# A change to a kernel

A Trainium2 kernel in raw Bass. Each change is traced through the code before it is run; then its result is given, and at the end why.

## The inputs

From the reference program:

~~~python
D_MODEL = 1024
BATCH = 1
SEQ = 1024
DEPTH = 1
DEC_BATCH = 8
DEC_SEQ = 8
PAST_LEN = 1024
PAGE_SIZE = 128
N_HEADS = 16
HEAD_DIM = 64
N_KV_HEADS = 4
GQA_GROUP = N_HEADS // N_KV_HEADS
WINDOW = 128
ATTN_BLOCK = WINDOW
Q_DIM = N_HEADS * HEAD_DIM
KV_DIM = N_KV_HEADS * HEAD_DIM
N_BUCKETS = 32
MAX_EXACT = N_BUCKETS // 2
MAX_DISTANCE = 128
D_CONV = D_MODEL
CONV_WIDTH = 31
N_GROUPS = 4
EXPERTS_PER_GROUP = 8
N_EXPERTS = N_GROUPS * EXPERTS_PER_GROUP
TOP_K = 2
D_EXPERT = 256
MOE_BLOCK = 128
EPS = 1e-6
IN_DIM = 2 * D_CONV + Q_DIM + 2 * KV_DIM + 2 * D_MODEL
SPLITS = [D_CONV, 2 * D_CONV, 2 * D_CONV + Q_DIM, 2 * D_CONV + Q_DIM + KV_DIM,
          2 * D_CONV + Q_DIM + 2 * KV_DIM, 2 * D_CONV + Q_DIM + 2 * KV_DIM + D_MODEL]
kernel_name = "hybrid_conformer_swa_hmoe_step"
_drawn_inputs = setup_inputs
def setup_inputs(seed: int = 0) -> dict:
    key = jax.random.key(seed)
    ks = jax.random.split(key, 28)
    def nrm(k, shape, scale):
        return jax.random.normal(k, shape, jnp.float32) * scale
    return {
        "x_prompt": nrm(ks[0], (BATCH, SEQ, D_MODEL), 1.0),
        "x_sample": nrm(ks[1], (DEC_BATCH, DEC_SEQ, D_MODEL), 1.0),
        "state_conv": nrm(ks[2], (DEC_BATCH, CONV_WIDTH - 1, D_CONV), 0.5),
        "cache_k": nrm(ks[3], (DEC_BATCH, WINDOW, N_KV_HEADS, HEAD_DIM), 1.0),
        "cache_v": nrm(ks[4], (DEC_BATCH, WINDOW, N_KV_HEADS, HEAD_DIM), 1.0),
        "norm_attn_g": 1.0 + nrm(ks[5], (D_MODEL,), 0.05),
        "w_in": nrm(ks[6], (D_MODEL, IN_DIM), D_MODEL ** -0.5),
        "q_norm_g": 1.0 + nrm(ks[7], (HEAD_DIM,), 0.05),
        "k_norm_g": 1.0 + nrm(ks[8], (HEAD_DIM,), 0.05),
        "rel_bias": nrm(ks[9], (N_BUCKETS, N_HEADS), 0.5),
        "attn_sinks": nrm(ks[10], (N_HEADS,), 0.5),
        "w_dw": nrm(ks[11], (CONV_WIDTH, D_CONV), CONV_WIDTH ** -0.5),
        "b_dw": nrm(ks[12], (D_CONV,), 0.02),
        "conv_ln_g": 1.0 + nrm(ks[13], (D_CONV,), 0.05),
        "conv_ln_b": nrm(ks[14], (D_CONV,), 0.02),
        "w_conv_out": nrm(ks[15], (D_CONV, D_MODEL), D_CONV ** -0.5),
        "b_conv_out": nrm(ks[16], (D_MODEL,), 0.02),
        "w_attn_out": nrm(ks[17], (Q_DIM, D_MODEL), Q_DIM ** -0.5),
        "w_out": nrm(ks[18], (D_MODEL, D_MODEL), D_MODEL ** -0.5),
        "norm_ffn_g": 1.0 + nrm(ks[19], (D_MODEL,), 0.05),
        "w_grp": nrm(ks[20], (D_MODEL, N_GROUPS), D_MODEL ** -0.5),
        "b_grp": nrm(ks[21], (N_GROUPS,), 0.01),
        "w_router": nrm(ks[22], (D_MODEL, N_EXPERTS), D_MODEL ** -0.5),
        "b_router": nrm(ks[23], (N_EXPERTS,), 0.01),
        "w_gate": nrm(ks[24], (N_EXPERTS, D_MODEL, D_EXPERT), D_MODEL ** -0.5),
        "w_up": nrm(ks[25], (N_EXPERTS, D_MODEL, D_EXPERT), D_MODEL ** -0.5),
        "w_down": nrm(ks[26], (N_EXPERTS, D_EXPERT, D_MODEL), D_EXPERT ** -0.5),
    }
def setup_inputs(seed=0):
    import zlib
    import numpy as np
    out = dict(_drawn_inputs(seed))
    spreads = {}
    factors = {'q_norm_g': 2.931,
     'attn_sinks': 7.774,
     'conv_ln_b': 3.376,
     'b_grp': 23.667,
     'b_router': 2.704}
    for name, (base, spread) in spreads.items():
        noise = np.random.default_rng([zlib.crc32(name.encode()), seed]).standard_normal(out[name].shape)
        drawn = base * np.exp(spread * noise) if base else spread * noise
        out[name] = jnp.asarray(drawn.astype(out[name].dtype))
    for name, factor in factors.items():
        out[name] = (out[name] * factor).astype(out[name].dtype)
    return out
~~~

## The kernel

This version passes the check below. Parts that the changes do not touch are left out, as marked.

~~~python
from contextlib import ExitStack
import numpy as np
import concourse.bass as bass
from concourse import mybir
F32 = mybir.dt.float32
F16 = mybir.dt.float16
I32 = mybir.dt.int32
U32 = mybir.dt.uint32
ALU = mybir.AluOpType
ACT = mybir.ActivationFunctionType
AX = mybir.AxisListType
ds = bass.ds
P = 128
D = 1024
KC = D // P
SEQ = 1024
NSEQ, DSEQ = 8, 8
T = SEQ + NSEQ * DSEQ
NT = SEQ // P
TT = NT + 1
TP = TT * P
THIRD = 364
TM = 3 * THIRD
TS = NSEQ * DSEQ
HS = TS // 2
SU = 8
HD, NH, NKV = 64, 16, 4
GQ = NH // NKV
KVW = NKV * HD
QKVW = D + 2 * KVW
WIN = 128
SW = WIN + HS
NB = 32
RW = 383
COPIES = 32
TAPS = 31
HIST = TAPS - 1
SLEN = HIST + DSEQ
GLU_W = HIST + SEQ + NSEQ * SLEN
COL_A, COL_B, COL_Q, COL_GA, COL_GB = 0, D, 2 * D, 2 * D + QKVW, 3 * D + QKVW
IN_DIM = 4 * D + QKVW
NG, EPG = 4, 8
# ... lines 43 to 48 stand in the diff
RP = 8 + NE
EPS = 1e-6
NEG = -1.0e30
S_X, S_W, S_H = 64.0, 128.0, 32.0
UNSCALE = 1.0 / (S_X * S_W)
class OnChip:
    pass
def mm3(pe, out, stat, mov, start, stop):
    pe.matmul(out, stat[0], mov[0], start=start, stop=False)
    pe.matmul(out, stat[0], mov[1], start=False, stop=False)
    return pe.matmul(out, stat[1], mov[0], start=False, stop=stop)
def rows_on_partitions(ap, count, width):
    return bass.AP(tensor=ap.tensor, offset=ap.offset, ap=[[0, count], [1, width]])
def high_weights(g):
    return g.big[:, 0:KC * QKVW // 2].bitcast(F16).rearrange("p (k n) -> p k n", k=KC)
def attention_phase(nc, sem, g, A):
    with ExitStack() as c:
        def sb(name, shape, dt):
            return c.enter_context(nc.sbuf_tensor(name, shape, dt))
        def ps(name, shape, dt):
            return c.enter_context(nc.psum_tensor(name, shape, dt))
        w_h, w_l = high_weights(g), g.w_qkv_l
        lent_h, lent_l = (buf[:].rearrange("p k n -> p (k n)").bitcast(F32) for buf in (g.oT_h, g.oT_l))
        x_in = lent_h[:, 0:4 * D].rearrange("p (a n) -> p a n", a=4)
        xg = lent_l[:, 0:2 * D].rearrange("p (a n) -> p a n", a=2)
# ... lines 74 to 122 left out
        w_high, w_low, sum_done, mean_done, rstd_done, xg_done, xT_done, x_high, xT_free = (
            sem("n_" + n) for n in ("w_high", "w_low", "sum", "mean", "rstd", "xg", "xT", "high", "xT_free"))
# ... lines 125 to 201 left out
        def _(pool):
# ... lines 203 to 218 left out
            for i0 in range(0, P, COPIES):
                pool.dma_start(bias[i0:i0 + COPIES],
                               bass.AP(tensor=A["dist_dram"].tensor, offset=P - 1 - i0,
# ... lines 222 to 230 left out
            for b4 in range(4):
                for r in range(GQ):
                    row = (b4 * GQ + r) * DSEQ
                    for own, first, count in ((0, 0, WIN), (1, WIN + b4 * DSEQ, DSEQ)):
                        pool.dma_start(g.s_bias[row:row + DSEQ, :, first:first + count],
                                       bass.AP(tensor=A["dist_dram"].tensor, offset=r * RW + P - 1 + own * WIN,
                                               ap=[[NH * RW - 1, DSEQ], [GQ * RW, NKV], [1, count]])).then_inc(sbias_ld, 16)
                    pool.dma_start(g.s_nsink[row:row + DSEQ, :],
                                   bass.AP(tensor=A["attn_sinks"].tensor, offset=r,
                                           ap=[[0, DSEQ], [GQ, NKV]]),
                                   allow_slow_non_contiguous=True).then_inc(ssnk_ld, 16)
            with pool.Fori(2, TT) as t:
# ... lines 243 to 246 left out
        def _(act):
# ... lines 248 to 255 left out
            def x_turned(t):
                act.wait_ge(xT_done, t + 1)
# ... lines 258 to 274 left out
            def split_qkv(t):
# ... lines 276 to 279 left out
                for half in range(2):
                    r = slice(half * HD, (half + 1) * HD)
# ... lines 282 to 352 left out
            with act.Fori(1, NT - 1) as t:
# ... lines 354 to 357 left out
        def _(dve):
# ... lines 359 to 361 left out
            dve.tensor_tensor(by_dist[:], psP[0:NH, 0:RW], mask[:], ALU.add).then_inc(dist_done, 1)
            def x_scale(t):
                dve.wait_ge(sum_done, t + 1)
                dve.tensor_scalar(x_ms[:, t:t + 1], x_ss[:, t:t + 1], 1.0 / D, EPS, ALU.mult, ALU.add).then_inc(mean_done, 1)
                dve.wait_ge(rstd_done, t + 1)
                dve.scalar_tensor_tensor(xg[:, t % 2], x_in[:, t % 4], x_rstd[:, t:t + 1], x_gain,
# ... lines 368 to 376 left out
            def mean_squares(t):
                dve.wait_ge(sq_done, t + 1)
                dve.tensor_reduce(ss[:], sq[:].rearrange("p (h d) -> p h d", d=HD), AX.X, ALU.add).then_inc(ss_done, 1)
                dve.wait_ge(ss_done, t + 1)
                dve.tensor_scalar(ms[:], ss[:], 1.0 / HD, EPS, ALU.mult, ALU.add).then_inc(ms_done, 1)
# ... lines 382 to 399 left out
            def split_qkv(t):
# ... lines 401 to 404 left out
                for half in range(2):
                    r = slice(half * HD, (half + 1) * HD)
# ... lines 407 to 411 left out
            def logits(t, grp, lo):
                n, s = 4 * t + grp, grp % 2
                dve.wait_ge(s_done, n + 1)
                dve.scalar_tensor_tensor(prob[:, s, :, lo:], psS[:, s, :, lo:], 1.0 / (S_X * S_X * 8.0),
                                         bias[:, grp * GQ:(grp + 1) * GQ, lo:], op0=ALU.mult,
                                         op1=ALU.add).then_inc(s_free, 1)
# ... lines 418 to 425 left out
            def denominator(t, grp):
# ... lines 427 to 429 left out
                dve.tensor_tensor(dent[:, s], den[:, s], esk[:, s], ALU.add).then_inc(dent_done, 1)
# ... lines 431 to 474 left out
            dve.memset(g.oT_h[:, :, T:TP], 0.0).then_inc(setup_done, 1)
            dve.memset(g.oT_l[:, :, T:TP], 0.0).then_inc(setup_done, 1)
# ... lines 477 to 507 left out
            with dve.Fori(1, NT) as t:
# ... lines 509 to 514 left out
        def _(pe):
# ... lines 516 to 519 left out
            def x_turn(t):
# ... lines 521 to 523 left out
                for k in range(KC):
                    last = pe.transpose(psT[:, k, :], xg[:, t % 2, k * P:(k + 1) * P], g.ident[:])
                last.then_inc(xT_done, 1)
            def early_pieces(t, pair):
                pe.wait_ge(w_low, 2 * pair + 2)
                for nb in range(3):
                    cols = slice(nb * 512, (nb + 1) * 512)
# ... lines 531 to 535 left out
            def half_piece(t, nb, half):
                if half == 0:
                    pe.wait_ge(proj_free, 3 * t + nb)
                cols = slice(nb * 512, (nb + 1) * 512)
# ... lines 540 to 653 left out
            with pe.Fori(1, NT - 1) as t:
# ... lines 655 to 661 left out
def conv_phase(nc, sem, g, A):
    with ExitStack() as c:
        def sb(name, shape, dt):
            return c.enter_context(nc.sbuf_tensor(name, shape, dt))
# ... lines 666 to 672 left out
        th = region[:, 2 * GLU_W:2 * GLU_W + TM]
# ... lines 674 to 724 left out
        def sample_oT(buf, r):
            rows = slice((r % 2) * HD, (r % 2 + 1) * HD)
            return buf[rows, :, SEQ:SEQ + TS].rearrange("d (a g e) n -> d a g e n", a=2, e=2)[:, :, :, r // 2]
# ... lines 728 to 760 left out
        def _(sp):
# ... lines 762 to 765 left out
            sp.sem_inc(w_ld, 16 * W32)
            with sp.Fori(W32, NP) as n:
# ... lines 768 to 771 left out
        def _(pool):
            pool.wait_ge(setup, 1)
            with pool.Fori(0, KC) as k:
# ... lines 775 to 791 left out
        def _(act):
# ... lines 793 to 803 left out
            def first_taps(k, p):
                act.wait_ge(glu_done, 2 * k + 1)
                act.wait_ge(even_done, k)
                act.sem_inc(taps_go, 1)
# ... lines 808 to 811 left out
                act.sem_inc(taps_go, 1)
                act.activation(y_odd, glu[:, p, 1:1 + SEQ], ACT.Copy,
                               scale=taps[:, ds(k, 1), 1:2].rearrange("p a b -> p (a b)")).then_inc(odd_done, 1)
            def sample_taps(k, p):
                act.wait_ge(glu_done, 2 * k + 2)
                act.sem_inc(taps_go, 1)
# ... lines 818 to 903 left out
            with act.Fori(1, KC // 2) as u:
# ... lines 905 to 944 left out
        def _(dve):
            dve.memset(glu[:, :, 0:HIST], 0.0).then_inc(setup, 1)
            dve.memset(ones[:], 1.0 / D).then_inc(setup, 1)
            dve.sem_inc(w_low, W32 - 1)
            dve.sem_inc(glu_free, 2)
# ... lines 950 to 954 left out
            def gated(i):
                dve.wait_ge(ex_mm, 2 * i + 2)
                dve.wait_ge(gb_out, i + 1)
                dve.scalar_tensor_tensor(thirds(gate_b[:]), thirds(gate_b[:]), 1.0, psa[:, :, 0:THIRD], op0=ALU.add,
                                         op1=ALU.mult).then_inc(v_out, 1)
            def chunk(k, p):
# ... lines 961 to 963 left out
                dve.scalar_tensor_tensor(glu[:, p, HIST:HIST + SEQ], th[:, 0:SEQ], 1.0, a_s[:, 0:SEQ],
                                         op0=ALU.add, op1=ALU.mult).then_inc(glu_done, 1)
                seqs = glu[:, p, HIST + SEQ:].rearrange("p (b n) -> p b n", b=NSEQ)
                dve.scalar_tensor_tensor(seqs[:, :, HIST:], th[:, SEQ:T].rearrange("p (b i) -> p b i", b=NSEQ), 1.0,
                                         a_s[:, SEQ:T].rearrange("p (b i) -> p b i", b=NSEQ),
                                         op0=ALU.add, op1=ALU.mult).then_inc(glu_done, 1)
            def sample_operands():
                for a in range(2):
                    rows = slice(a * HD, (a + 1) * HD)
                    dve.wait_ge(s_q_high, a + 1)
                    dve.scalar_tensor_tensor(s_qT_l[rows], ps_q[:, a], g.gq64[0:HD, 0:1], s_qT_h[rows],
                                             op0=ALU.mult, op1=ALU.subtract).then_inc(s_q_low, 1)
                dve.wait_ge(s_kn_high, 2)
                for a in range(2):
                    rows = slice(a * HD, (a + 1) * HD)
                    dve.scalar_tensor_tensor(s_kn_l[rows], ps_k[:, a], S_X, s_kn_h[rows],
# ... lines 980 to 989 left out
            def sample_softmax():
                for grp in range(NKV):
                    dve.wait_ge(s_mm, grp + 1)
                    dve.scalar_tensor_tensor(s_p[:, 2 * grp:2 * grp + 2], ps_s[:, grp % 2], 1.0 / (S_X * S_X * 8.0),
                                             g.s_bias[:, grp:grp + 1].to_broadcast([P, 2, SW]),
                                             op0=ALU.mult, op1=ALU.add).then_inc(s_logit, 1)
# ... lines 996 to 1006 left out
                dve.memset(y[:, :, T:TM], 0.0).then_inc(setup, 1)
# ... lines 1008 to 1010 left out
                dve.tensor_tensor(s_st[:, 5], s_st[:, 3], s_st[:, 4], ALU.add).then_inc(s_stat, 1)
# ... lines 1012 to 1036 left out
            def conv(k, p, u, first=False):
                seqs = glu[:, p, HIST + SEQ:].rearrange("p (b n) -> p b n", b=NSEQ)
                y_p = row(y, k)[:, 0:SEQ]
                y_s = row(y, k)[:, SEQ:T]
# ... lines 1041 to 1043 left out
                for j in range(2, TAPS):
# ... lines 1045 to 1048 left out
                    dve.scalar_tensor_tensor(y_j, glu[:, p, j:j + SEQ], tap, y_j, op0=ALU.mult,
                                             op1=ALU.add).then_inc(tap_done, 1)
# ... lines 1051 to 1061 left out
                dve.tensor_reduce(y_s, prods, AX.X, ALU.add).then_inc(tap_done, 1)
                dve.wait_ge(tap_done, NTAP * k + TAPS - 2)
                dve.tensor_tensor(y_p, y_p, y_odd, ALU.add).then_inc(tap_done, 1)
                dve.wait_ge(tap_done, NTAP * k + NTAP)
                dve.sem_inc(glu_free, 1)
# ... lines 1067 to 1083 left out
            with dve.Fori(1, KC // 2) as u:
# ... lines 1085 to 1101 left out
            dve.tensor_scalar(thirds(var), psb[:, :, 0:THIRD], EPS, None, ALU.add).then_inc(v_done, 1)
# ... lines 1103 to 1109 left out
            dve.tensor_scalar(var, var, -0.5, 1.5, ALU.mult, ALU.add).then_inc(r_done, 1)
# ... lines 1111 to 1113 left out
            def swish_low(k):
                dve.wait_ge(zi, k + 1)
                dve.wait_ge(zt, k + 1)
                dve.scalar_tensor_tensor(row(y, k), slot(work, k), 1.0, slot(work2, k), op0=ALU.add,
# ... lines 1118 to 1139 left out
        def _(pe):
            def product(n, pos, out, done, by_col, some=(0, 1, 2)):
                pe.wait_ge(w_low, n + W32)
                for s in some:
                    cols = slice(s * THIRD, (s + 1) * THIRD)
# ... lines 1145 to 1155 left out
            def half(j):
                return slice(HD * (j // 2), HD * (j // 2) + HD)
# ... lines 1158 to 1165 left out
            def sample_scores():
# ... lines 1167 to 1169 left out
                for grp in range(NKV):
                    r, heads = half(grp), slice(32 * (grp % 2), 32 * (grp % 2) + 32)
# ... lines 1172 to 1196 left out
            def sample_values():
# ... lines 1198 to 1200 left out
                for u in range(SU):
                    grp, h = u // 2, u % 2
                    cols = slice(grp * HD, (grp + 1) * HD)
                    for b4 in range(4):
                        rows = slice(32 * b4, 32 * b4 + 32)
                        mm3(pe, ps_o[rows, u], (s_pT_h[:, u, rows], s_pT_l[:, u, rows]),
                            (s_v_h[:, 4 * h + b4, cols], s_v_l[:, 4 * h + b4, cols]), True, False)
                        last = mm3(pe, ps_o[rows, u], (s_pn_h[:, u, rows], s_pn_l[:, u, rows]),
# ... lines 1209 to 1252 left out
            with pe.Fori(1, KC // 2) as u:
# ... lines 1254 to 1283 left out
def merge_phase(nc, sem, g, A):
    with ExitStack() as c:
        def sb(name, shape, dt):
            return c.enter_context(nc.sbuf_tensor(name, shape, dt))
# ... lines 1288 to 1325 left out
        def _(pool):
            by_chunk = A["gates"].rearrange("(i j) p n -> j p i n", i=2)
            with pool.Fori(0, KC) as j:
# ... lines 1329 to 1337 left out
        def _(act):
            act.sem_inc(out_a, 3)
# ... lines 1340 to 1355 left out
            with act.Fori(0, KC - 2) as j:
# ... lines 1357 to 1360 left out
            with act.Fori(KC - 2, KC) as j:
# ... lines 1362 to 1365 left out
        def _(dve):
            dve.memset(g.mT_h[:, :, TM:TP], 0.0).then_inc(lo, 1)
            dve.memset(g.mT_l[:, :, TM:TP], 0.0).then_inc(lo, 1)
            dve.sem_inc(g_used, 2)
            dve.sem_inc(w_low, 2)
            dve.sem_inc(w_free, 2)
# ... lines 1372 to 1380 left out
            def step(j, s):
# ... lines 1382 to 1384 left out
                dve.scalar_tensor_tensor(slot(u, n), gate_cols(j, 0, s), 1.0, slot(conv, n), op0=ALU.add,
                                         op1=ALU.mult).then_inc(u_done, 1)
                dve.wait_ge(u_done, n + 1)
                dve.scalar_tensor_tensor(slot(m, n), gate_cols(j, 1, s), UNSCALE, slot(u, n), op0=ALU.mult,
                                         op1=ALU.add).then_inc(m_done, 1)
# ... lines 1390 to 1392 left out
            def chunk(j):
# ... lines 1394 to 1397 left out
                dve.sem_inc(g_used, 1)
            with dve.Fori(0, KC - 2) as j:
                low(j)
                chunk(j)
            with dve.Fori(KC - 2, KC) as j:
                chunk(j)
        @block.tensor
        def _(pe):
            with pe.Fori(0, KC) as j:
                with pe.Fori(0, 3) as s:
# ... lines 1408 to 1416 left out
                pe.sem_inc(w_free, 1)
def ffn_phase(nc, sem, g, A):
    with ExitStack() as c:
        def sb(name, shape, dt):
            return c.enter_context(nc.sbuf_tensor(name, shape, dt))
        def ps(name, shape, dt):
            return c.enter_context(nc.psum_tensor(name, shape, dt))
        GU = 2 * DE
        HK = KC // 2
        W_GU, W_DN = KC * GU, 2 * D
        wo_h, wo_l = g.wo_h, g.wo_l
        xnT_f = g.xnT[:].rearrange("p a k n -> p (a k n)").bitcast(F32)
        big_f = g.big[:]
        gu32_a = sb("e_gu32", [P, 2, KC, GU], F32)
        d32_a = sb("e_d32", [P, 2, 2, D], F32)
        gu32 = [gu32_a[:, 0], gu32_a[:, 1]] + [s[:, 0:W_GU].rearrange("p (k n) -> p k n", k=KC) for s in (xnT_f, big_f)]
        d32 = [d32_a[:, 0], d32_a[:, 1]] + [s[:, W_GU:W_GU + W_DN].rearrange("p (k n) -> p k n", k=2)
                                            for s in (xnT_f, big_f)]
        gu = sb("e_gu", [P, 2, 2, KC, GU], F16)
        d = sb("e_d", [P, 2, 2, 2, D], F16)
        gu_h, gu_l, d_h, d_l = gu[:, 0], gu[:, 1], d[:, 0], d[:, 1]
        rest = W_GU + W_DN
        xg = xnT_f[:, rest:rest + 2 * D].rearrange("p (a n) -> p a n", a=2)
        th, sg, hid = (xnT_f[:, rest + 2 * D + i * DE:rest + 2 * D + (i + 1) * DE] for i in range(3))
        hT = xnT_f[:, rest + 2 * D + 3 * DE:rest + 2 * D + 4 * DE].bitcast(F16).rearrange("p (a k n) -> p a k n", a=2, k=2)
        hT_h, hT_l = hT[:, 0], hT[:, 1]
# ... lines 1443 to 1448 stand in the diff
        r_l = sb("o_r_l", [P, KC, RP], F16)
        rb = sb("o_rb", [P, RP], F32)
        hn = sb("o_hn", [P, 2, D], F32)
        y_o = hn
        room = sb("o_room", [P, W_GU + W_DN], F32)
        gu32.append(room[:, 0:W_GU].rearrange("p (k n) -> p k n", k=KC))
        d32.append(room[:, W_GU:].rearrange("p (k n) -> p k n", k=2))
        x_in = room[:, 0:3 * D].rearrange("p (a n) -> p a n", a=3)
        gain = room[:, 3 * D:4 * D]
        hnT_f = room[:, 4 * D:5 * D]
        hnT = hnT_f.bitcast(F16).rearrange("p (a k n) -> p a k n", a=2, k=KC)
        hnT_h, hnT_l = hnT[:, 0], hnT[:, 1]
        small = room[:, 5 * D:]
        lg = small[:, 0:TT * RP].rearrange("p (t n) -> p t n", n=RP)
        oh = small[:, TT * RP:TT * RP + 8 * NE].rearrange("p (k t n) -> p k t n", k=2, n=NE)
        picked = small[:, TT * RP + 8 * NE:TT * RP + 16 * NE].rearrange("p (k t n) -> p k t n", k=2, n=NE)
        em = picked[:, 0].rearrange("p t (g e) -> p t g e", g=NG)
        es = small[:, TT * RP + 16 * NE:TT * RP + 16 * NE + TT * EPG].rearrange("p (t n) -> p t n", n=EPG)
        r32 = hnT_f[:, 0:KC * RP].rearrange("p (k n) -> p k n", k=KC)
        ss = sb("o_ss", [P, 1], F32)
        ms = sb("o_ms", [P, 1], F32)
        rstd = sb("o_rstd", [P, 1], F32)
        iota = sb("r_iota", [P, NE], F32)
        upper = sb("r_upper", [P, P], F32)
# ... lines 1473 to 1476 left out
        gix = sb("r_gix", [P, TT, 8], U32)
# ... lines 1478 to 1481 left out
        eix = sb("r_eix", [P, TT, 8], U32)
# ... lines 1483 to 1486 left out
        prior = sb("r_prior", [P, 2, NE], F16)
# ... lines 1488 to 1491 left out
        base = sb("r_base", [P, 2, TT], F32)
        dest = sb("r_dest", [P, 2, TT], U32)
        pair = sb("r_pair", [P, 2, TT, 2], F32)
        ctl = sb("r_ctl", [1, NBLK + NOV + 1], I32)
        cnt = gain[0:1, 0:5 * NE].rearrange("p (a n) -> p a n", a=5)
        cnt_i = gain[0:1, 5 * NE:6 * NE + 2].bitcast(I32)
        late = gain[0:1, 7 * NE:7 * NE + 4 * NOV].rearrange("p (a n) -> p a n", a=4)
        cmp = hnT_f[0:1, 0:NOV * NE].rearrange("p (b n) -> p b n", b=NOV)
        psH = ps("o_psH", [P, 2, D], F32)
        psT = ps("o_psT", [P, KC, P], F32)
        psM = ps("o_psM", [P, 512], F32)
        psN = ps("o_psN", [P, 512], F32)
        psR = psM[:, 0:TT * NE].rearrange("p (t n) -> p t n", n=NE)
        psC = psH[:, 1, 0:NE]
        psX = psN[:, 0:2 * P].rearrange("p (k n) -> p k n", k=2)
        psL = psN[:, 2 * P:2 * P + RP]
        psG = psH[:, 0].rearrange("p (a n) -> p a n", a=2)
        psY = psH[:, 1]
        r_ld, rb_ld, gain_ld, iota_ld, upper_ld, unused_st = (
            sem("o_" + n) for n in ("r_ld", "rb_ld", "gain_ld", "iota_ld", "upper_ld", "unused_st"))
        x_ld = (sem("o_x_ld0"), sem("o_x_ld1"), sem("o_x_ld2"))
        mm, h_done, sum_done, mean_done, rstd_done, hn_done, hn_st, h_st = (
            sem("o_" + n) for n in ("mm", "h", "sum", "mean", "rstd", "hn", "hn_st", "h_st"))
        T_done, T_high, T_low, l_mm, l_done, r_cut = (
            sem("o_" + n) for n in ("T", "T_high", "T_low", "l_mm", "l", "r_cut"))
        picked_done = sem("r_picked")
# ... lines 1518 to 1523 stand in the diff
        d_ld = tuple(sem("e_d_ld" + n) for n in "abcdx")
        xg_ld = (sem("e_xg_ld0"), sem("e_xg_ld1"))
        y_st = (sem("e_y_st0"), sem("e_y_st1"))
        gu_high, gu_low = (sem("e_gu_high0"), sem("e_gu_high1")), (sem("e_gu_low0"), sem("e_gu_low1"))
        d_high, d_low = sem("e_d_high"), sem("e_d_low")
        xT_done, xT_high, xT_low, gu_mm, th_done, sg_done, hid_done = (
            sem("e_" + n) for n in ("xT", "xT_high", "xT_low", "gu_mm", "th", "sg", "hid"))
        hT_done, hT_high, hT_low, y_mm, y_out = (sem("e_" + n) for n in ("hT", "hT_high", "hT_low", "y_mm", "y_out"))
        idx_done, idx_y_done = sem("e_idx"), sem("e_idx_y")
        block = c.enter_context(nc.Block())
        halves = (slice(0, HK), slice(HK, KC))
        BATCHES = ((0, 4), (4, 7), (7, TT))
        PICKS = (1, 2, 4)
        MARKS = (1, 3, 6)
        def staged(i, v=0):
            if i < 7:
                return ((0, 16), (1, 16), (0, 32), (1, 32), (2, 16), (3, 16), (4, 16))[i]
            f = (i - 7) % 4
            return f, 16 * (v + (i - 7) // 4) + (48 if f < 2 else 32)
        def token(b):
            return pairs.bitcast(U32)[:, ds(b, 1), 0]
        def weight(b):
            return pairs[:, ds(b, 1), 1]
        def rounds(eng):
# ... lines 1548 to 1550 left out
        def _(sp):
# ... lines 1552 to 1556 left out
            def store_h(t):
                sp.wait_ge(h_done, t + 1)
                sp.dma_start(A["y_all"][t * P:(t + 1) * P, :], x_in[:, t % 3]).then_inc(h_st, 16)
# ... lines 1560 to 1566 left out
                    sp.wait_ge(d_low, used)
                sp.dma_start(d32[f], A["w_dn"][b].rearrange("p (k n) -> p k n", k=2)).then_inc(d_ld[f], 16)
            load_x(0)
            sp.dma_start(r32, A["w_rt"]).then_inc(r_ld, 16)
            sp.dma_start(gain, rows_on_partitions(A["norm_ffn_g"], P, D)).then_inc(gain_ld, 16)
            load_x(1)
            sp.dma_start(rb[:], rows_on_partitions(A["b_rt"], P, RP)).then_inc(rb_ld, 16)
            load_x(2)
            sp.dma_start(iota[:], A["c_iota"]).then_inc(iota_ld, 16)
            sp.dma_start(upper[:], A["c_upper"]).then_inc(upper_ld, 16)
            sp.dma_start(A["pair_dram"].rearrange("(p n) a -> p (n a)", p=P), A["c_unused"]).then_inc(unused_st, 16)
            load_expert(0, 0, 0)
            load_expert(1, 1, 0)
            for t in range(TT):
                store_h(t)
                if t + 3 < TT:
                    load_x(t + 3)
                if t == 4:
                    load_expert(2, 0, 1)
                if t == 6:
                    load_expert(3, 1, 2)
            sp.wait_ge(mm, TT)
            load_expert(4, 2, 0)
            load_expert(5, 3, 0)
            by_column = A["pair_dram"].rearrange("(p n) a -> n p a", p=P)
# ... lines 1592 to 1597 stand in the diff
                col = sp.value_load(ctl[0:1, NBLK + i:NBLK + i + 1], min_val=0, max_val=NCOL - 1)
                sp.dma_start(pairs[:, NE + 2 * i + 1], by_column[ds(col, 1)].rearrange("n p a -> (n p) a")).then_inc(late_ld, 16)
            sp.wait_ge(h_st, 16 * TT)
            sp.wait_ge(l_mm, TT)
            load_expert(6, 4, 0)
            for b in range(7, 12):
                load_expert(b, (b - 7) % 4, b - 3 if b > 10 else b - 4)
            def load_any(b, f):
                e = sp.value_load(ctl[0:1, ds(b, 1)], min_val=0, max_val=NE - 1)
                for half in range(2):
                    sp.wait_ge(gu_low[half], b - 3)
                    sp.dma_start(gu32[f][:, halves[half]].rearrange("p k n -> p (k n)"),
                                 A[("w_gu0", "w_gu1")[half]][ds(e, 1)].rearrange("a p n -> (a p) n")).then_inc(gu_ld[f][half], 16)
                sp.wait_ge(d_low, b - 3)
                sp.dma_start(d32[f].rearrange("p k n -> p (k n)"),
                             A["w_dn"][ds(e, 1)].rearrange("a p n -> (a p) n")).then_inc(d_ld[f], 16)
            with sp.Fori(1, few) as v:
                for q in range(4):
                    load_any(4 * v + 8 + q, (q + 1) % 4)
        @block.gpsimd
        def _(pool):
            def root(t):
                pool.wait_ge(mean_done, t + 1)
                pool.wait_ge(hn_done, t)
                pool.tensor_tensor(rstd[:], ms[:], g.neg_half[:, 0:1], ALU.pow).then_inc(rstd_done, 1)
            def store_hn(t):
                pool.wait_ge(hn_done, t + 1)
                pool.wait_ge(hn_st, 16 * t)
                pool.dma_start(A["hn_dram"][t * P:(t + 1) * P, :], hn[:, t % 2]).then_inc(hn_st, 16)
            def scatter_pairs(n):
                pool.wait_ge(slots_done, n + 1)
                for t in range(*BATCHES[n]):
                    rows = P if t < NT else TS
                    for k in range(2):
# ... lines 1632 to 1651 stand in the diff
                pool.sem_inc(scatter_go, 1)
# ... lines 1653 to 1658 stand in the diff
            pool.wait_ge(unused_st, 16)
            for t in range(TT):
                root(t)
                store_hn(t)
                if t == 6:
                    scatter_pairs(0)
            scatter_pairs(1)
            scatter_pairs(2)
            pool.wait_ge(hn_st, 16 * TT)
# ... lines 1668 to 1695 stand in the diff
            def turned(t):
                act.wait_ge(T_done, t + 1)
                act.wait_ge(l_mm, t)
                act.activation(hnT_h, psT[:], ACT.Copy, scale=S_X).then_inc(T_high, 1)
            def squares(t):
                act.wait_ge(h_done, t + 1)
                act.wait_ge(mean_done, t)
                if t > 1:
                    act.wait_ge(hn_st, 16 * (t - 1))
                act.activation(hn[:, t % 2], x_in[:, t % 3], ACT.Square, accum_out=ss[:]).then_inc(sum_done, 1)
            def exps(n):
                a, b = BATCHES[n]
                act.wait_ge(gexp, PICKS[n])
                act.activation(gex[:, a:b], gex[:, a:b], ACT.Exp).then_inc(gexp_out, 1)
                act.wait_ge(eexp, PICKS[n])
                act.activation(ratio[:, a:b], ratio[:, a:b], ACT.Exp).then_inc(eexp_out, 1)
            def cut(load, p, half):
                f, need = load
                act.wait_ge(gu_ld[f][half], need)
                act.activation(gu_h[:, p, halves[half]], gu32[f][:, halves[half]], ACT.Copy,
                               scale=S_W).then_inc(gu_high[half], 1)
            def cut_down(load, p):
                f, need = load
                act.wait_ge(d_ld[f], need)
                act.activation(d_h[:, p], d32[f], ACT.Copy, scale=S_W).then_inc(d_high, 1)
            def rows(b, p):
                act.wait_ge(xT_done, b + 1)
                act.activation(xT_h[:, p], psT[:], ACT.Copy, scale=S_X).then_inc(xT_high, 1)
            def gate(b, p):
                act.wait_ge(gu_mm, b + 1)
                act.wait_ge(sg_done, b)
                act.activation(th, psG[:, p, 0:DE], ACT.Tanh, scale=0.5 * UNSCALE).then_inc(th_done, 1)
            def hidden(b):
                act.wait_ge(hT_done, b + 1)
                act.wait_ge(y_mm, b)
                act.activation(hT_h, psX, ACT.Copy, scale=0.5 * UNSCALE * UNSCALE * S_H).then_inc(hT_high, 1)
# ... lines 1732 to 1738 stand in the diff
                gate(b, p)
                cut(staged(i + 2, v), p, 0)
                if not first or p:
                    result(b - 1, 1 - p, u if p else u - 1, first)
                rows(b + 2, p)
                hidden(b)
                cut(staged(i + 2, v), p, 1)
                if not first or p:
                    cut_down(staged(i + 1, v), 1 - p)
            act.wait_ge(r_ld, 16)
            act.activation(r_h[:], r32, ACT.Copy, scale=S_W).then_inc(r_cut, 1)
            for t in range(TT):
                if t:
                    turned(t - 1)
                squares(t)
                if t == 1:
                    cut(staged(0), 0, 0)
                    cut(staged(0), 0, 1)
                if t == 2:
                    cut_down(staged(0), 0)
                    cut(staged(1), 1, 0)
                if t == 3:
                    cut(staged(1), 1, 1)
                    cut_down(staged(1), 1)
# ... lines 1763 to 1768 left out
            rows(0, 0)
            rows(1, 1)
            for i in range(6):
                body(i, i, 0, i // 2, i < 2)
            few = rounds(act)
            with act.Fori(0, few) as v:
                for i in range(6, 10):
                    body(4 * v + i, i, v, 2 * v + i // 2)
            b, u = 4 * few + 6, 2 * few + 3
# ... lines 1778 to 1780 left out
            cut_down(staged(7, few), 1)
# ... lines 1782 to 1786 left out
        def _(dve):
# ... lines 1788 to 1792 left out
            def residual(t):
                dve.wait_ge(mm, t + 1)
                dve.wait_ge(x_ld[t % 3], 16 * (t // 3 + 1))
                dve.scalar_tensor_tensor(x_in[:, t % 3], psH[:, t % 2], UNSCALE, x_in[:, t % 3], op0=ALU.mult,
                                         op1=ALU.add).then_inc(h_done, 1)
            def mean(t):
                dve.wait_ge(sum_done, t + 1)
                dve.tensor_scalar(ms[:], ss[:], 1.0 / D, EPS, ALU.mult, ALU.add).then_inc(mean_done, 1)
# ... lines 1801 to 1807 left out
            def logits(t):
                dve.wait_ge(l_mm, t + 1)
                dve.scalar_tensor_tensor(lg[:, t], psL, UNSCALE, rb[:], op0=ALU.mult, op1=ALU.add).then_inc(l_done, 1)
            def pick(a, b):
# ... lines 1812 to 1822 left out
                done(dve.tensor_tensor(goh[:, a:b], iota[:, 0:NG].unsqueeze(1).to_broadcast([P, w, NG]),
# ... lines 1824 to 1826 left out
                done(dve.tensor_reduce(es[:, a:b], em[:, 0:w].rearrange("p t g e -> p t e g"), AX.X, ALU.add))
# ... lines 1828 to 1834 left out
            def mark(a, b):
                w, o = b - a, 3 if a == 7 else 0
                done(dve.tensor_copy(eid[:, :, a:b], eix[:, a:b, 0:2].rearrange("p t k -> p k t")))
                done(dve.scalar_tensor_tensor(eid[:, :, a:b], eid[:, :, a:b], float(NG),
                                              gi[:, a:b].unsqueeze(1).to_broadcast([P, 2, w]), op0=ALU.mult, op1=ALU.add))
                for k in range(2):
                    last = dve.tensor_tensor(oh[:, k, o:o + w], iota[:, 0:NE].unsqueeze(1).to_broadcast([P, w, NE]),
                                             eid[:, k, a:b].unsqueeze(2).to_broadcast([P, w, NE]), ALU.is_equal)
                done(last)
                last = dve.tensor_tensor(both[:, a:b], oh[:, 0, o:o + w], oh[:, 1, o:o + w], ALU.add)
# ... lines 1845 to 1848 left out
            def sum_before(n):
                b = BATCHES[n][0]
                dve.wait_ge(both_done, MARKS[n - 1])
                done(dve.tensor_reduce(prior_f[:], both[:, 0:b].rearrange("p t e -> p e t"), AX.X, ALU.add))
                dve.tensor_copy(prior[:, n - 1], prior_f[:]).then_inc(both_done, 1)
            def shares(n):
                a, b = BATCHES[n]
                dve.wait_ge(gexp_out, n + 1)
                done(dve.tensor_reduce(den[:, 0, a:b], gex[:, a:b], AX.X, ALU.add))
                dve.wait_ge(eexp_out, n + 1)
                done(dve.scalar_tensor_tensor(den[:, 1, a:b], ratio[:, a:b], 1.0, den[:, 0, a:b], op0=ALU.add,
# ... lines 1860 to 1865 left out
            def slots(n):
# ... lines 1867 to 1878 left out
                done(dve.tensor_reduce(rank[:, :, a:b], picked[:, :, 0:w], AX.X, ALU.add))
                done(dve.tensor_copy(rank_i[:, :, a:b], rank[:, :, a:b]))
                done(dve.tensor_scalar(level[:, :, a:b], rank_i[:, :, a:b], 7, None, ALU.arith_shift_right))
                done(dve.scalar_tensor_tensor(base[:, :, a:b], level[:, :, a:b], float(NE - P * NCOL), eid[:, :, a:b],
                                              op0=ALU.mult, op1=ALU.add))
                dve.scalar_tensor_tensor(dest[:, :, a:b], rank[:, :, a:b], float(NCOL), base[:, :, a:b], op0=ALU.mult,
                                         op1=ALU.add).then_inc(slots_done, 1)
            def control():
# ... lines 1887 to 1889 left out
                done(dve.tensor_scalar(cnt_i[:, 0:NE], psC[0:1], 1.0, float(BLK - 1), ALU.max, ALU.add))
# ... lines 1891 to 1893 left out
                done(dve.tensor_tensor_scan(cnt[:, 1], one[:], cnt[:, 0], 0.0, ALU.mult, ALU.add))
                done(dve.tensor_tensor(cnt[:, 2], cnt[:, 1], cnt[:, 0], ALU.subtract))
                which = iota[0:1, 0:NOV]
                done(dve.tensor_tensor(cmp, cnt[:, 1].unsqueeze(1).to_broadcast([1, NOV, NE]),
                                       which.unsqueeze(2).to_broadcast([1, NOV, NE]), ALU.is_le))
                done(dve.tensor_reduce(late[:, 0], cmp, AX.X, ALU.add))
                done(dve.tensor_tensor(cmp, iota[0:1].unsqueeze(1).to_broadcast([1, NOV, NE]),
                                       late[:, 0].unsqueeze(2).to_broadcast([1, NOV, NE]), ALU.is_equal))
                done(dve.tensor_tensor(cmp, cmp, cnt[:, 2].unsqueeze(1).to_broadcast([1, NOV, NE]), ALU.mult))
                done(dve.tensor_reduce(late[:, 1], cmp, AX.X, ALU.add))
                done(dve.tensor_tensor(late[:, 1], which, late[:, 1], ALU.subtract))
                done(dve.scalar_tensor_tensor(late[:, 1], late[:, 1], float(NE), late[:, 0], op0=ALU.mult, op1=ALU.add))
                done(dve.tensor_scalar(late[:, 1], late[:, 1], float(NE), float(NCOL - 1), ALU.add, ALU.min))
                done(dve.tensor_scalar(late[:, 0], late[:, 0], float(NE - 1), None, ALU.min))
                dve.tensor_copy(ctl[:, 0:NE], iota[0:1])
# ... lines 1909 to 1911 left out
                done(dve.tensor_scalar(cnt_i[:, NE:NE + 1], cnt[:, 1, NE - 1:NE], 13.0, None, ALU.add))
# ... lines 1913 to 1922 left out
            def rows(b, p):
# ... lines 1924 to 1926 left out
            def gate(b, p):
                dve.wait_ge(th_done, b + 1)
                dve.scalar_tensor_tensor(sg, th, 1.0, psG[:, p, 0:DE], op0=ALU.add, op1=ALU.mult).then_inc(sg_done, 1)
# ... lines 1930 to 1936 left out
            def body(b, i, first=False):
# ... lines 1938 to 1940 left out
                rows(b + 2, p)
# ... lines 1942 to 1993 left out
            dve.memset(xg, 0.0).then_inc(xg_zero, 1)
            control()
            rows(0, 0)
            rows(1, 1)
            for i in range(6):
                body(i, i, i == 0)
            few = rounds(dve)
            with dve.Fori(0, few) as v:
                for i in range(6, 10):
                    body(4 * v + i, i)
            b = 4 * few + 6
# ... lines 2005 to 2010 left out
        def _(pe):
            def quarter(t, i):
                cols = slice(i // 2 * 512, (i // 2 + 1) * 512)
# ... lines 2014 to 2021 left out
                for k in range(KC):
                    last = pe.transpose(psT[:, k, :], hn[:, t % 2, k * P:(k + 1) * P], g.ident[:])
                last.then_inc(T_done, 1)
            def route(t):
                pe.wait_ge(T_low, t + 1)
                pe.wait_ge(l_done, t)
                for k in range(KC):
                    last = mm3(pe, psL, (hnT_h[:, k, :], hnT_l[:, k, :]), (r_h[:, k, :], r_l[:, k, :]), k == 0,
                               k == KC - 1)
                last.then_inc(l_mm, 1)
            def ranks(n):
                a, b = BATCHES[n]
                pe.wait_ge(both_done, MARKS[n])
                for t in range(a, b):
                    if n:
                        pe.matmul(psR[:, t], ones[:], prior[:, n - 1], start=True, stop=False)
                    for s in range(a, t):
                        pe.matmul(psR[:, t], ones[:], both[:, s], start=s == 0, stop=False)
                    last = pe.matmul(psR[:, t], upper_h[:], both[:, t], start=t == 0, stop=True)
                last.then_inc(rank_mm, 1)
            def totals():
                a, b = BATCHES[-1]
                pe.matmul(psC, ones[:], prior[:, 1], start=True, stop=False)
                for s in range(a, b):
# ... lines 2046 to 2052 stand in the diff
                last.then_inc(xT_done, 1)
            def gate_up(b, p, first=False):
                pe.wait_ge(gu_low[0], b + 1)
                pe.wait_ge(gu_low[1], b + 1)
                pe.wait_ge(xT_low, b + 1)
                if not first:
                    pe.wait_ge(hid_done, b - 1)
                for k in range(KC):
                    last = mm3(pe, psG[:, p], (xT_h[:, p, k, :], xT_l[:, p, k, :]),
                               (gu_h[:, p, k], gu_l[:, p, k]), k == 0, k == KC - 1)
                last.then_inc(gu_mm, 1)
            def turn_hidden(b):
                pe.wait_ge(hid_done, b + 1)
                pe.wait_ge(hT_low, b)
                for k in range(2):
                    last = pe.transpose(psX[:, k, :], hid[:, k * P:(k + 1) * P], g.ident[:])
                last.then_inc(hT_done, 1)
            def down(b, p):
                pe.wait_ge(d_low, b + 1)
                pe.wait_ge(hT_low, b + 1)
                pe.wait_ge(y_out, b)
                for n in range(2):
                    cols = slice(n * 512, (n + 1) * 512)
                    for k in range(2):
                        last = mm3(pe, psY[:, cols], (hT_h[:, k, :], hT_l[:, k, :]),
# ... lines 2078 to 2110 left out
            few = rounds(pe)
            with pe.Fori(0, few + 1) as v:
# ... lines 2113 to 2118 left out
            b = 4 * few + 6
# ... lines 2120 to 2126 left out
def program(nc, arrays, debug=None):
    A = dict(arrays)
    A["dist_dram"] = nc.dram_tensor("dist_dram", [COPIES * NH, RW], F32).ap()
    A["gates"] = nc.dram_tensor("gates", [2 * KC, P, TM], F32).ap()
    A["hn_dram"] = nc.dram_tensor("hn_dram", [TP, D], F32).ap()
    A["pair_dram"] = nc.dram_tensor("pair_dram", [P * NCOL, 2], F32).ap()
    g = OnChip()
    with ExitStack() as c:
        def sb(name, shape, dt, ctx=c):
            return ctx.enter_context(nc.sbuf_tensor(name, shape, dt))
        held = []
        def sem(name):
            held.append(nc.alloc_semaphore(name=name))
            return held[-1]
# ... lines 2141 to 2150 left out
        xnT = g.xnT = sb("xnT", [P, 2, KC, TP], F16)
# ... lines 2152 to 2184 left out
def unused_slots():
    pairs = np.zeros((P * NCOL, 2), np.float32)
    pairs[:, 0] = np.full(P * NCOL, T, np.uint32).view(np.float32)
    return pairs.reshape(P, -1)
def layout(x_prompt, x_sample, state_conv, cache_k, cache_v, norm_attn_g, w_in, q_norm_g, k_norm_g, rel_bias,
# ... lines 2190 to 2194 left out
    x_all[SEQ:T] = x_sample.reshape(TS, D)
    def chunks(w):
        return w.reshape(KC, P, -1, P).transpose(2, 1, 0, 3).reshape(-1, P, KC * P)
    def by_channel(v):
        return v.reshape(KC, P).T
# ... lines 2200 to 2213 left out
    return {k: np.ascontiguousarray(v) for k, v in {
# ... lines 2215 to 2219 left out
        "stateT": state_conv.transpose(2, 0, 1), "tapsT": w_dw.T.reshape(KC, P, TAPS).transpose(1, 0, 2),
# ... lines 2221 to 2229 left out
OUTPUTS = {"y_all": (TP, D), "sc_prompt": (D, HIST), "ck_prompt": (WIN, KVW), "cv_prompt": (WIN, KVW),
           "sc_sample": (D, NSEQ, HIST), "ck_sample": (NSEQ, WIN, KVW), "cv_sample": (NSEQ, WIN, KVW)}
def kernel(**inputs):
# ... lines 2233 to 2241 left out
    y = r["y_all"]
    kv = (WIN, NKV, HD)
    return (y[0:SEQ].reshape(1, SEQ, D), y[SEQ:T].reshape(NSEQ, DSEQ, D), r["sc_prompt"].T.reshape(1, HIST, D),
# ... lines 2245 to 2247 left out
~~~

## The check

Each version is built for the chip and then run in the instruction-level simulator with its race detector on. The run must end, and the outputs must be finite and agree with the reference within bounds. A version can fail by a data race, a semaphore race, a deadlock, NaN or inf, wrong values, a read of memory that it has not written, or a refusal by the build. The simulator fills memory that was never written with NaN and refuses most reads of bytes that still belong to an earlier tile. The race detector takes semaphore waits and drains, with what follows from them, as order. Queue order serves between TensorE's matmuls and transposes, except in the row-tile case below; on another engine it does not order a compute instruction's write after an earlier compute instruction's read, whatever the distance. It also counts as data races, when nothing orders them, two engines on one PSUM bank and 32-partition quadrant, reads included; two matmuls from different row tiles of one tiling mode into one bank and quadrant; and two Pool instructions in which different Q7 cores both read or both write the same 16 partitions, the cores being counted from each operand's start partition. A wait on an engine's compute instruction covers its earlier compute instructions. Most reads of SBUF or PSUM bytes last written under another tensor's name are refused, padding included.

## Change 1, to the kernel above

~~~diff
--- before.py
+++ after.py
@@ -43,6 +43,7 @@
 NE = NG * EPG
 DE = 256
 BLK = 128
+LOW = 96
 NOV = 16
 NBLK = NE + 2 * NOV
 NCOL = (T + BLK - 1) // BLK * NE + 1
@@ -1443,6 +1444,8 @@
         xT = big_f[:, rest:rest + 2 * D].bitcast(F16).rearrange("p (b a k n) -> p b a k n", b=2, a=2, k=KC)
         xT_h, xT_l = xT[:, 0], xT[:, 1]
         pairs = big_f[:, rest + 2 * D:rest + 2 * D + 2 * NBLK].rearrange("p (b a) -> p b a", a=2)
+        pairs_up = sb("e_pairs_up", [BLK - LOW, NE, 2], F32)
+        nobody = sb("e_nobody", [BLK - LOW, 1], U32)
         idx = sb("e_idx", [P, 2], U32)
         idx_y = sb("e_idx_y", [P, 2], U32)
         r_h = sb("o_r_h", [P, KC, RP], F16)
@@ -1518,6 +1521,7 @@
         step, gexp, gexp_out, eexp, eexp_out, both_done, rank_mm, slots_done, toks, scat, ctl_done = (
             sem("r_" + n) for n in ("step", "gexp", "gexp_out", "eexp", "eexp_out", "both", "rank_mm", "slots", "toks",
                                     "scat", "ctl"))
+        up_ld, nobody_done = sem("e_up_ld"), sem("e_nobody")
         pairs_ld, late_ld, xg_zero, all_out = sem("e_pairs_ld"), sem("e_late_ld"), sem("e_xg_zero"), sem("e_all_out")
         gather_go, scatter_go = sem("e_gather_go"), sem("e_scatter_go")
         gu_ld = tuple((sem("e_gu_ld0" + n), sem("e_gu_ld1" + n)) for n in "abcdx")
@@ -1592,6 +1596,7 @@
             sp.dma_start(pairs[:, NE:].rearrange("p b a -> p (b a)"), A["c_unused"][:, 0:4 * NOV]).then_inc(late_ld, 16)
             sp.wait_ge(scat, 16 * 2 * TT)
             sp.dma_start(pairs[:, 0:NE], A["pair_dram"].rearrange("(p n) a -> p n a", p=P)[:, 0:NE]).then_inc(pairs_ld, 16)
+            sp.dma_start(pairs_up[:], A["pair_dram"].rearrange("(p n) a -> p n a", p=P)[LOW:BLK, 0:NE]).then_inc(up_ld, 16)
             few = rounds(sp)
             sp.wait_ge(late_ld, 16)
             for i in range(NOV):
@@ -1632,20 +1637,41 @@
                         pool.indirect_dma_start(out=A["pair_dram"],
                                                 out_offset=bass.IndirectOffsetOnAxis(ap=dest[0:rows, k, t:t + 1], axis=0),
                                                 in_=pair[0:rows, k, t, :], in_offset=None).then_inc(scat, 16)
-            def gather(b, p, u, first=False):
-                if not first:
-                    pool.wait_ge(xg_ld[p], 16 * u)
+            def own_tokens(b):
+                return ((slice(0, LOW), pairs.bitcast(U32)[0:LOW, b, 0:1]),
+                        (slice(LOW, BLK), pairs_up[:].bitcast(U32)[:, b, 0:1]))
+            def gather_own(b):
+                p, u = b % 2, b // 2
+                if b > 1:
+                    pool.wait_ge(xg_ld[p], 32 * u)
+                    pool.wait_ge(xT_done, b - 1)
+                for rows, tokens in own_tokens(b):
+                    pool.indirect_dma_start(out=xg[rows, p], out_offset=None, in_=A["hn_dram"],
+                                            in_offset=bass.IndirectOffsetOnAxis(ap=tokens, axis=0),
+                                            bounds_check=T - 1, oob_is_err=False).then_inc(xg_ld[p], 16)
+            def scatter_own(b):
+                p, u = b % 2, b // 2
+                if b > 1:
+                    pool.wait_ge(y_st[p], 32 * u)
+                pool.wait_ge(y_out, b + 1)
+                for rows, tokens in own_tokens(b):
+                    pool.indirect_dma_start(out=A["y_all"], out_offset=bass.IndirectOffsetOnAxis(ap=tokens, axis=0),
+                                            in_=y_o[rows, p], in_offset=None, compute_op=ALU.add,
+                                            bounds_check=T - 1, oob_is_err=False).then_inc(y_st[p], 16)
+            def gather(b, p, u):
+                pool.wait_ge(xg_ld[p], 32 * u)
                 pool.tensor_copy(idx[:, p:p + 1], token(b)).then_inc(idx_done, 1)
                 pool.wait_ge(idx_done, b + 1)
-                if not first:
-                    pool.wait_ge(xT_done, b - 1)
+                pool.wait_ge(xT_done, b - 1)
                 pool.sem_inc(gather_go, 1)
                 pool.indirect_dma_start(out=xg[:, p], out_offset=None, in_=A["hn_dram"],
                                         in_offset=bass.IndirectOffsetOnAxis(ap=idx[:, p:p + 1], axis=0),
                                         bounds_check=T - 1, oob_is_err=False).then_inc(xg_ld[p], 16)
-            def scatter(b, p, u, first=False):
-                if not first:
-                    pool.wait_ge(y_st[p], 16 * u)
+                pool.indirect_dma_start(out=xg[LOW:BLK, p], out_offset=None, in_=A["hn_dram"],
+                                        in_offset=bass.IndirectOffsetOnAxis(ap=nobody[:, 0:1], axis=0),
+                                        bounds_check=T - 1, oob_is_err=False).then_inc(xg_ld[p], 16)
+            def scatter(b, p, u):
+                pool.wait_ge(y_st[p], 32 * u)
                 pool.tensor_copy(idx_y[:, p:p + 1], token(b)).then_inc(idx_y_done, 1)
                 pool.wait_ge(idx_y_done, b + 1)
                 pool.wait_ge(y_out, b + 1)
@@ -1653,6 +1679,10 @@
                 pool.indirect_dma_start(out=A["y_all"],
                                         out_offset=bass.IndirectOffsetOnAxis(ap=idx_y[:, p:p + 1], axis=0),
                                         in_=y_o[:, p], in_offset=None, compute_op=ALU.add,
+                                        bounds_check=T - 1, oob_is_err=False).then_inc(y_st[p], 16)
+                pool.indirect_dma_start(out=A["y_all"],
+                                        out_offset=bass.IndirectOffsetOnAxis(ap=nobody[:, 0:1], axis=0),
+                                        in_=y_o[LOW:BLK, p], in_offset=None, compute_op=ALU.add,
                                         bounds_check=T - 1, oob_is_err=False).then_inc(y_st[p], 16)
             pool.iota(pair[:].bitcast(U32)[:, :, :, 0], [[0, 2], [P, TT]], base=0, channel_multiplier=1).then_inc(toks, 1)
             pool.wait_ge(toks, 1)
@@ -1668,28 +1698,32 @@
             pool.wait_ge(h_st, 16 * TT)
             pool.wait_ge(xg_zero, 1)
             pool.wait_ge(pairs_ld, 16)
-            gather(0, 0, 0, True)
-            gather(1, 1, 0, True)
-            gather(2, 0, 1)
-            gather(3, 1, 1)
-            gather(4, 0, 2)
-            gather(5, 1, 2)
-            scatter(0, 0, 0, True)
-            gather(6, 0, 3)
-            scatter(1, 1, 0, True)
-            gather(7, 1, 3)
-            scatter(2, 0, 1)
+            pool.wait_ge(up_ld, 16)
+            for b in range(6):
+                gather_own(b)
+            scatter_own(0)
+            gather_own(6)
+            scatter_own(1)
+            gather_own(7)
+            scatter_own(2)
+            for b in range(8, NE):
+                gather_own(b)
+                scatter_own(b - 5)
+            pool.iota(nobody[:], [[0, 1]], base=T, channel_multiplier=0).then_inc(nobody_done, 1)
+            pool.sem_inc(idx_done, NE)
+            pool.sem_inc(idx_y_done, NE - 5)
             few = rounds(pool)
+            pool.wait_ge(nobody_done, 1)
             pool.wait_ge(late_ld, 16 * NOV + 16)
-            with pool.Fori(0, few) as v:
+            with pool.Fori(NE // 4 - 2, few) as v:
                 for q in range(4):
                     gather(4 * v + 8 + q, q % 2, 2 * v + 4 + q // 2)
                     scatter(4 * v + 3 + q, (q + 1) % 2, 2 * v + (q + 3) // 2)
             for q in range(5):
                 scatter(4 * few + 3 + q, (q + 1) % 2, 2 * few + (q + 3) // 2)
-            pool.wait_ge(y_st[0], 32 * few + 64)
+            pool.wait_ge(y_st[0], 64 * few + 128)
             pool.sem_inc(all_out, 1)
-            pool.wait_ge(y_st[1], 32 * few + 64)
+            pool.wait_ge(y_st[1], 64 * few + 128)
             pool.sem_inc(all_out, 1)
         @block.scalar
         def _(act):
@@ -1732,7 +1766,7 @@
             def result(b, p, u, first=False):
                 act.wait_ge(y_mm, b + 1)
                 if not first:
-                    act.wait_ge(y_st[p], 16 * u)
+                    act.wait_ge(y_st[p], 32 * u)
                 act.activation(y_o[:, p], psY, ACT.Copy, scale=weight(b)).then_inc(y_out, 1)
             def body(b, i, v, u, first=False):
                 p = i % 2
@@ -2046,7 +2080,7 @@
                     last = pe.matmul(psC, ones[:], both[:, s], start=False, stop=s == b - 1)
                 last.then_inc(rank_mm, 1)
             def turn(b, p, u):
-                pe.wait_ge(xg_ld[p], 16 * u + 16)
+                pe.wait_ge(xg_ld[p], 32 * u + 32)
                 pe.wait_ge(xT_low, b)
                 for k in range(KC):
                     last = pe.transpose(psT[:, k, :], xg[:, p, k * P:(k + 1) * P], g.ident[:])
~~~

### Trace

1. Hunks in order.
- `LOW = 96`: new constant, so `BLK - LOW` = 32.
- New SBUF tensors `pairs_up` [32, 32, 2] F32 and `nobody` [32, 1] U32.
- New semaphores `up_ld` and `nobody_done`.
- SP: new DMA `pair_dram[LOW:BLK, 0:NE]` into `pairs_up`, +16 on `up_ld`.
- Pool: `own_tokens`, `gather_own`, `scatter_own`, with two indirect DMAs per block, offsets read straight from `pairs` and `pairs_up`. `gather` gains a second DMA into `xg[LOW:BLK, p]` with offsets `nobody`. Waits go from `16 * u` to `32 * u`.
- `scatter` gains a second DMA from `y_o[LOW:BLK, p]` into `y_all` with offsets `nobody`.
- Pool main sequence: blocks 0..31 unrolled, `iota` of `nobody`, `sem_inc` on `idx_done` and `idx_y_done`, loop start 6, final waits doubled.
- ACT `result`: `y_st` wait doubled.
- PE `turn`: `xg_ld` wait doubled.

2. First writes. `pairs_up` is written by the SP DMA after `sp.wait_ge(scat, 16 * 2 * TT)`, and Pool reads it after `pool.wait_ge(up_ld, 16)`. Source row p = 96..127 lands on partitions 0..31, matching `pairs[96:128, 0:NE]`. `nobody` is written by `pool.iota(... base=T, channel_multiplier=0)`, and `pool.wait_ge(nobody_done, 1)` stands before the first `gather`. All 32 entries hold T = 1088, above `bounds_check=T - 1`, so every row is skipped with `oob_is_err=False`. Growth is 256 + 4 bytes per partition; the total cannot be formed from the printed lines.

3. Operands. Offset patterns are `pairs.bitcast(U32)[0:LOW, b, 0:1]` (96 rows) and `pairs_up[...][:, b, 0:1]` (32 rows), both starting at partition 0, with b a Python integer. Data rows are `xg[0:96]` and `xg[96:128]`, partitions from dim 0. Indirect and accumulating DMAs are issued from GpSimd, as the Trainium skill page "DMA: Bandwidth & Descriptors" requires. The Trainium skill does not say whether an indirect data operand may start at partition 96. No printed line shows a refusal.

4. `xg_ld` counts. Each gather of either kind adds 2 × 16 = 32 to `xg_ld[p]`.
- b = 0: 0 to 32 on `xg_ld[0]`; PE `turn(0, 0, 0)` waits 32.
- b = 2: Pool waits `xg_ld[0] >= 32` and `xT_done >= 1`, then the count runs to 64; PE waits `32 * 1 + 32` = 64.
- b = 31: p = 1, u = 15, waits 480, ends at 512.
- b = 32 (v = 6, q = 0): u = 2·6 + 4 = 16, waits 512, ends at 544.
Can a wait be met by the next pair's increments? The next pair on p issues only after `32 * u` and `xT_done >= b - 1`, which needs the PE transposes of block b − 2. Every wait is a whole multiple of 32, so it needs both DMAs in flight. Counts close.

5. `y_st` counts. `scatter_own(0)` adds 32 to `y_st[0]`. `scatter_own(2)` waits 32; ACT `result(2, 0, 1)` waits 32 before overwriting `y_o[:, 0]`. The last own scatter is b = 31 − 5 = 26. The loop's first is 4·6 + 3 = 27, p = 1, u = 12 + 1 = 13, waiting 416: odd blocks 1..25 number 13, and 13 × 32 = 416. The tail ends at block `4 * few + 7`, giving `2 * few + 4` blocks per parity, times 32 = `64 * few + 128`, equal to the final waits.

6. `idx_done` and `idx_y_done`. `sem_inc(idx_done, NE)` makes 32; `gather(32)` copies, makes 33, waits b + 1 = 33. `sem_inc(idx_y_done, NE - 5)` makes 27; `scatter(27)` makes 28 and waits 28. Both agree. No earlier wait on these semaphores remains, since the own forms dropped the copies and their waits together. Reuse of `idx[:, p]` is covered by `xg_ld[p] >= 32 * u`, which includes the previous gather that read it.

7. Loop bound. `Fori(NE // 4 - 2, few)` starts at 6. The printed line adds 13.0 to a running count, but the lines that turn it into `few` are left out. With 32 own blocks, `4 * few + 8 >= 32` means few ≥ 6. If few = 6, the loop has no trips, no plain `gather` runs, and the tail still runs `scatter(27..31)`. So plain `scatter` runs on every input.

8. The two DMAs of `gather_own`. They write `xg[0:96, p]` and `xg[96:128, p]`, disjoint bytes. The earlier `dve.memset(xg, 0.0)` is ordered by `pool.wait_ge(xg_zero, 1)`. This pair is clear of conflict.

9. The two DMAs of `scatter_own`. Both have `out=A["y_all"]` with `compute_op=ALU.add`, and no wait stands between them. Do they touch the same bytes? Slots 0..95 and 96..127 of one expert column hold distinct tokens, since a token picks two different experts and has one rank in each. The rows actually written are disjoint, and unused slots carry T and are skipped. Both name the whole tensor, as consecutive scatters on opposite parities already did before the change. Whether the detector takes the named extent or the resolved rows is not stated, so this stays open.

10. Consecutive scatters. Can blocks b and b + 1 hold one token, with two accumulates on one row? The page "DMA: Bandwidth & Descriptors" warns that an unordered accumulate loses a write. `scatter_own(b + 1)` waits `y_out >= b + 2` and `y_st >= 32 * u`, covering scatter b − 1; scatter b is unordered against it. From `mark`, `eid = NG * e + gi`. Both picks of a token share the group gi, so their ids differ by a multiple of 4. Neighbouring own blocks therefore hold different tokens, and block b − 4 is covered through the same-parity wait. In the overflow region the `pairs` columns `NE + 2 * i + 1` are filled and the even ones keep T, unchanged by the diff. Resolved rows do not collide.

11. The dummy DMAs. In `gather`, the first DMA writes `xg[:, p]`, the second names `xg[LOW:BLK, p]`, with no wait between. The overlap is partitions 96..127 of SBUF, a static pattern on the destination side. The same page states that two DMAs on one queue are not ordered. The second moves no data, as all its indices are out of bounds, so the values are safe. As named accesses these are two unordered writes to the same 32 × 4 KiB. This arises only when few ≥ 7. Overflow needs an expert above 128 tokens: the mean is 2176 / 32 = 68, but `b_grp` is scaled to a spread near 0.24, skewing groups, so overflow is possible and not certain. The 32 repeated indices in the dummy scatter write nothing; its read of `y_o[96:128, p]` follows `y_out >= b + 1`.

12. Weighing. Counts, first writes and data all agree, so deadlock, NaN and wrong values have no support. The remaining risk is a reported data race on named extents: the unordered pair in step 11, and less so step 9. Step 9's pattern of unordered scatters naming all of `y_all` exists in the version before, which points to resolved rows being counted, under which skipped rows touch nothing. The riskiest new access is the dummy gather into `xg[LOW:BLK, p]`, closed only by `base=T` with `bounds_check=T - 1, oob_is_err=False`. The forecast is a pass, with a data race the leading alternative.

Verdict before the run: it passes the check (chance of passing: 60 in 100).

### Result

The version failed with a data race.

~~~text
RaceCondition: Single-core race (core 0)
WRITE(xnT) without proper synchronization with prior op WRITE(xnT) that updates e_xg_ld0 to 528, but this WRITE only waited on e_xg_ld0 >= 512 since its last clear or decrement (33 increments before that are not counted). Both are SDMA packets (numbered per (queue, engine) ring, over the whole run, in the order their producers registered them): prior is packets on SWDGE queue 0 (qPoolDynamic) engines 0,1,2,3,4,5,6,7,8,9,10,11,12,13,14,15 (#232 on engine 0); current is packets on SWDGE queue 0 (qPoolDynamic) engines 0,1,2,3,4,5,6,7,8,9,10,11,12,13,14,15 (#233 on engine 0): the two DMAs spray th [cut]
Prior Instruction I-8932 :  PL DMACopy out=[dt.float32@xnT_set+6144:[[9216, 128], [1, 1024]]] in=[dt.float32@hn_dram_set:[[1024, 1152], [1, 1024]], dt.uint32@e_idx_set:[[2, 128], [1, 1]], R[Pool_val_1087_8930]] queue=qPoolDynamic mode=Copy oob_is_err=False cce_op=AluOpType.bypass single_packet=False ant_dge_precooked=False  update:S[e_xg_ld0]+=16
Current Instruction I-8935 :  PL DMACopy out=[dt.float32@xnT_set+890880:[[9216, 32], [1, 1024]]] in=[dt.float32@hn_dram_set:[[1024, 1152], [1, 1024]], dt.uint32@e_nobody_set:[[1, 32], [1, 1]], R[Pool_val_1087_8933]] queue=qPoolDynamic mode=Copy oob_is_err=False cce_op=AluOpType.bypass single_packet=False ant_dge_precooked=False  update:S[e_xg_ld0]+=16
~~~

## Trying a fix

Step 11 found it: I-8932 writes `xg[:, p]`, taking `e_xg_ld0` to 528 = 32·16 + 16 at block 32; I-8935 writes the same partitions 96 to 127 through `nobody`, after waiting only for 512. In this gather's SBUF destination, skipped rows still count as a write. The message is cut.

~~~diff
--- before.py
+++ after.py
@@ -1668,4 +1668,6 @@
                                         in_offset=bass.IndirectOffsetOnAxis(ap=idx[:, p:p + 1], axis=0),
                                         bounds_check=T - 1, oob_is_err=False).then_inc(xg_ld[p], 16)
+                pool.wait_ge(xg_ld[p], 32 * u + 16)
+                pool.sem_inc(gather_go, 1)
                 pool.indirect_dma_start(out=xg[LOW:BLK, p], out_offset=None, in_=A["hn_dram"],
                                         in_offset=bass.IndirectOffsetOnAxis(ap=nobody[:, 0:1], axis=0),
~~~

The new wait needs all 16 increments of the first gather, and the second gather issues after it, so neither write is unordered and PE's 32 * u + 32 still closes. `gather_go` has no printed waiter. No tensor or semaphore is added. The remaining risk is the `nobody` scatter, never reached before: its read of `y_o` overlaps only a read, and its rows in `y_all` are all skipped. Chance of passing: 85 in 100.

The patched version deadlocked.

~~~text
DeadlockException: Deadlock detected!
simulate(): machine quiescent with 5 timeline(s) still parked — deadlock:
  The program has branches, so an instruction said to be still to come may never run.
  Core 0: PL is stuck at I-9033 (EventSemaphore, just before kernel.py:1667): e_xT (Sem168) is 32 and must be >= 33. Everything found on this core that adds to it has run; PE I-11432 (Matmult, kernel.py:2088) is the last in program order.
  Core 0: PE is stuck at I-11568 (EventSemaphore, just after kernel.py:60): barrier_Pool_Activation_PE_DVE_SP_release (Sem97) is 0 and must be >= 1. PL I-11575 (EventSemaphore) would add 4, but comes 83 instructions after I-9033, where PL is stuck.
[cut]
~~~

### A second try, on top of the first

The first fault is gone: Pool passed the ordered pair for blocks 32 and 33, and a hidden fault shows. Pool is stuck at `e_xT` >= 33, the `xT_done >= b - 1` wait of block 34, while PE has finished with 32 turns. A run has 4 * few + 8 blocks, so 32 turns mean few = 6. `Fori(NE // 4 - 2, few)` is then `Fori(6, 6)`, yet its body ran: the loop evidently tests after its body, against step 7. The change's 32 unrolled blocks left no trip over. The left-out lines after `13.0` likely make 6 the least value of few. A repair can leave one trip: 28 own blocks, loop start 5, `idx_done` raised to 28 and `idx_y_done` to 23. Raising few could pass NBLK. The other printed loops on few start at 0 or 1. The message is cut.

~~~diff
--- before.py
+++ after.py
@@ -1709,14 +1709,14 @@
             gather_own(7)
             scatter_own(2)
-            for b in range(8, NE):
+            for b in range(8, NE - 4):
                 gather_own(b)
                 scatter_own(b - 5)
             pool.iota(nobody[:], [[0, 1]], base=T, channel_multiplier=0).then_inc(nobody_done, 1)
-            pool.sem_inc(idx_done, NE)
-            pool.sem_inc(idx_y_done, NE - 5)
+            pool.sem_inc(idx_done, NE - 4)
+            pool.sem_inc(idx_y_done, NE - 9)
             few = rounds(pool)
             pool.wait_ge(nobody_done, 1)
             pool.wait_ge(late_ld, 16 * NOV + 16)
-            with pool.Fori(NE // 4 - 2, few) as v:
+            with pool.Fori(NE // 4 - 3, few) as v:
                 for q in range(4):
                     gather(4 * v + 8 + q, q % 2, 2 * v + 4 + q // 2)
~~~

With few = 6 the loop takes v = 5 alone: gathers 28 to 31 and scatters 23 to 26; the tail scatters 27 to 31. Gather 28 waits 448 = 14 * 32, scatter 23 waits 352 = 11 * 32, and each parity ends at 512. The index counts become 29 and 24, as waited for. The `nobody` scatters of blocks 27 and 28 already ran without a race. What remains is a fault later than the deadlock, in the tail or the output comparison. Chance of passing: 88 in 100.

The patched version passed the check.

The pass confirms `Fori(NE // 4 - 3, few)` and its counts for this input; the patched version was not run on a chip. The first wait is a real order and cures the race. It gives up the overlap of the two gathers. The second try takes the gathers of blocks 28 to 31 and the scatters of blocks 23 to 26 out of the own form. The added `pool.sem_inc(gather_go, 1)` was not tested alone. The `nobody` scatter still has no such wait, and no run reported it. That 6 is the least `few` rests on left-out lines, as the try said.

## Why change 1 failed

Two rules decide the two faults. The first comes from the check and the message: an indirect gather counts as a write of its named SBUF destination even when its indices are out of bounds, and two such writes that overlap need an order between them, here a wait. The Trainium skill page "DMA: Bandwidth & Descriptors" agrees that a shared queue does not order two DMAs. Before the change each block had one gather, and the next into its slot waited for it.

The second comes from the deadlock: `pool.Fori` with equal bounds ran its body once, so its start must lie below `few`. Before the change it started at 0, well below. The race was therefore met in a trip that should not exist. It does not show that `few` was 7 or more.

On a chip, all `nobody` entries are 1088, above `bounds_check=T - 1`, so likely nothing is written.

The trace in hindsight. Step 11 found the exact pair, "two unordered writes to the same 32 × 4 KiB", and step 12 dismissed it. Step 12 carried an inference from index-addressed DRAM destinations over to a gather whose destination is a static SBUF pattern, a difference that step 11 had noted itself. Step 4's numbers already held the gap: the wait is 512 and the pair ends at 544.

Step 7 is where the second fault was missed. It took "few = 6" to mean "the loop has no trips", without support from a printed line, and no printed loop on `few` before the change relied on running no trips. Step 12's claim that a deadlock has "no support" fell with it. Step 11 then limited the pair to "few ≥ 7"; the runs show it at few = 6. A loop start raised to the least value of its bound deserved a question of its own. The counts in steps 4 to 6 recount correctly where `few` is above 6; at `few` = 6 the extra trip breaks the totals of step 5.

To carry over. When a change adds a DMA, even one that only balances a semaphore count, compare its named SBUF destination with those of earlier DMAs that may still be in flight. If two overlap, look for a wait on the earlier DMA's full increment; out-of-bounds indices and a shared queue do not order the two for the race detector. When a change raises a loop's start, check that the bound still exceeds it on every input; do not count on zero trips.
